# A change to a kernel

A Trainium2 kernel in Tile for eight cores. Each change is traced through the code before it is run; then its result is given, and at the end why.

## The inputs

From the reference program:

~~~python
D_MODEL = 2048
BATCH = 1
SEQ = 256
DEPTH = 1
MIX_W = D_MODEL // 2
DIFF_HEADS = 8
DIFF_HEAD_DIM = MIX_W // DIFF_HEADS // 2
DIFF_V_DIM = 2 * DIFF_HEAD_DIM
CONV_CH = MIX_W
CONV_WIDTH = 31
RET_HEADS = 8
RET_HEAD_DIM = MIX_W // RET_HEADS
N_BRANCH = 3
XATTN_HEADS = 4
XATTN_HEAD_DIM = D_MODEL // XATTN_HEADS
MEM_TOKENS = 256
FFN_HIDDEN = -(-8 * D_MODEL // (3 * 256)) * 256
ROPE_THETA = 10000.0
Q_BLOCK = 128
RET_CHUNK = 128
EPS = 1e-6
NEG_INF = -1e30
IN_SPLITS = [MIX_W, MIX_W, MIX_W,
             2 * CONV_CH,
             MIX_W, MIX_W, MIX_W, MIX_W,
             N_BRANCH * D_MODEL]
IN_COLS = sum(IN_SPLITS)
kernel_name = "hybrid_diffattn_conformer_retention_block"
_drawn_inputs = setup_float32
def setup_float32(seed: int = 0) -> dict:
    key = jax.random.key(0)
    ks = jax.random.split(key, 24)
    f32 = jnp.float32
    def nrm(k, shape, fan_in):
        return jax.random.normal(k, shape, f32) * fan_in ** -0.5
    def gain(k, shape):
        return 1.0 + 0.02 * jax.random.normal(k, shape, f32)
    return {
        "x": jax.random.normal(ks[0], (BATCH, SEQ, D_MODEL), f32),
        "mem": jax.random.normal(ks[1], (BATCH, MEM_TOKENS, D_MODEL), f32),
        "norm_mix": gain(ks[2], (DEPTH, D_MODEL)),
        "w_in": nrm(ks[3], (DEPTH, D_MODEL, IN_COLS), D_MODEL),
        "diff_lambda": 0.1 * jax.random.normal(ks[4], (DEPTH, 4, DIFF_HEAD_DIM), f32),
        "diff_subln": gain(ks[5], (DEPTH, DIFF_V_DIM)),
        "conv_w": nrm(ks[6], (DEPTH, CONV_WIDTH, CONV_CH), CONV_WIDTH),
        "conv_b": 0.02 * jax.random.normal(ks[7], (DEPTH, CONV_CH), f32),
        "conv_ln_g": gain(ks[8], (DEPTH, CONV_CH)),
        "conv_ln_b": 0.02 * jax.random.normal(ks[9], (DEPTH, CONV_CH), f32),
        "ret_gn_g": gain(ks[10], (DEPTH, MIX_W)),
        "w_branch": nrm(ks[11], (DEPTH, N_BRANCH, MIX_W, D_MODEL), MIX_W),
        "w_out": nrm(ks[12], (DEPTH, D_MODEL, D_MODEL), D_MODEL),
        "norm_xattn": gain(ks[13], (DEPTH, D_MODEL)),
        "norm_mem": gain(ks[14], (DEPTH, D_MODEL)),
        "xattn_wq": nrm(ks[15], (DEPTH, D_MODEL, D_MODEL), D_MODEL),
        "xattn_wkv": nrm(ks[16], (DEPTH, D_MODEL, 2 * D_MODEL), D_MODEL),
        "xattn_wo": nrm(ks[17], (DEPTH, D_MODEL, D_MODEL), D_MODEL),
        "norm_ffn": gain(ks[18], (DEPTH, D_MODEL)),
        "ffn_w13": nrm(ks[19], (DEPTH, D_MODEL, 2 * FFN_HIDDEN), D_MODEL),
        "ffn_w2": nrm(ks[20], (DEPTH, FFN_HIDDEN, D_MODEL), FFN_HIDDEN),
        "norm_final": gain(ks[21], (D_MODEL,)),
    }
def setup_float32(seed=0):
    import zlib
    import numpy as np
    out = dict(_drawn_inputs(seed))
    spreads = {}
    factors = {'norm_mix': 2.689,
     'diff_lambda': 8.0,
     'diff_subln': 5.912,
     'conv_b': 4.267,
     'conv_ln_g': 8.0,
     'conv_ln_b': 8.0,
     'ret_gn_g': 8.0,
     'norm_xattn': 8.0,
     'norm_mem': 8.0,
     'norm_ffn': 12.021,
     'norm_final': 7.615}
    for name, (base, spread) in spreads.items():
        noise = np.random.default_rng([zlib.crc32(name.encode()), seed]).standard_normal(out[name].shape)
        drawn = base * np.exp(spread * noise) if base else spread * noise
        out[name] = __import__('jax').numpy.asarray(drawn.astype(out[name].dtype))
    for name, factor in factors.items():
        out[name] = (out[name] * factor).astype(out[name].dtype)
    return out
def setup_inputs():
    return {k: jnp.asarray(v).astype(jnp.bfloat16) for k, v in setup_float32(0).items()}
~~~

## The kernel

This version passes the check below. Parts that the changes do not touch are left out, as marked.

~~~python
import math
import numpy as np
import ml_dtypes
import concourse.bass as bass
import concourse.tile as tile
from concourse import mybir
from concourse.replica_groups import get_cc_xor_peer_info
BF = mybir.dt.bfloat16
HF = mybir.dt.float16
F32 = mybir.dt.float32
ALU = mybir.AluOpType
ACTF = mybir.ActivationFunctionType
AX = mybir.AxisListType
GROUPS = [list(range(8))]
# ... lines 15 to 32 left out
def _tables():
# ... lines 34 to 54 left out
    packed = bf(np.concatenate([rot(32, 2), rot(64, 1), mask], 1))
# ... lines 56 to 64 left out
    return bf(ident), packed, trig, dec.reshape(1024, 256).astype(np.float16)
def kernel(tc, ins, outs):
    nc = tc.nc
    out = outs[0]
# ... lines 69 to 72 left out
    dec_d = nc.inline_tensor(decn, name="c_decay")
    pid = nc.sync.partition_id()
    pid_pe = nc.tensor.partition_id()
    pid_dve = nc.vector.partition_id()
    x = ins["x"]
    mem = ins["mem"]
    w_in = ins["w_in"]
    OFF = {'wca': 0, 'wcb': 4096, 'wrq': 8192, 'wrk': 12288, 'wtk': 16384, 'wdq': 28672, 'wdk': 32768, 'wg0': 36864, 'wg1': 45056, 'wg2': 53248, 'w13': 0, 'aa0': 45056, 'wkv': 61440, 'wo': 61440, 'gfin': 69632, 'aT0': 73728, 'aT1': 75264, 'wb': 77824, 'aa1': 77824, 'xt': 90112, 'memt': 90112, 'x1a0': 90112, 'x1a1': 94336, 'diag': 98560, 'mT': 98560, 'oa0': 98560, 'oa1': 102656, 'xT': 106752, 'o0': 106752, 'o1': 110848, 'wq': 114944, 'wout': 131328, 'w2': 114944, 'x_junk': 139520, 'm_junk': 151808, 'yall': 139520, 'x2a0': 139520, 'x2a1': 143744, 'mga0': 151808, 'mga1': 156032, 'cst': 151808, 'csta': 153856, 'fa0': 151808, 'fa1': 156032, 'tabs': 160256, 'packed': 164352, 'x10': 164352, 'x11': 165376, 'mgd0': 166400, 'rgs': 167168, 'yc': 168192, 'u': 169216, 'rq_o': 169792, 'rk_o': 170304, 'dq_o': 170816, 'dk_o': 171328, 'x20': 167168, 'x21': 168192, 'x2h0': 169216, 'x2h1': 169728, 'x2l0': 170240, 'x2l1': 170752, 'oT0': 171264, 'x1p0': 57344, 'x1p1': 57888, 'x2p0': 58432, 'x2p1': 58976, 'fp0': 59520, 'fp1': 60064, 'fact0': 90112, 'fth00': 98560, 'fth01': 99968, 'fact1': 94336, 'fth10': 101376, 'fth11': 102784, 'cmu': 155904, 'xn': 114944, 'mn': 0, 'kh': 160256, 'vh': 162304, 'wsrc': 151808}
    from contextlib import ExitStack
    with ExitStack() as st:
        P_ = st.enter_context(tc.tile_pool(name="main", bufs=1))
        BIG = st.enter_context(tc.tile_pool(name="big", bufs=1))
        class P:
            @staticmethod
            def tile(shape, dtype, name):
                if name in OFF:
                    return BIG.tile(shape, dtype, name=name, offset=OFF[name])
                return P_.tile(shape, dtype, name=name)
        st.enter_context(tc.manual_schedule(engines={mybir.EngineType.PE, mybir.EngineType.Pool}))
        WK = st.enter_context(tc.tile_pool(name="wk", bufs=2))
        nhalf = P.tile([128, 4], F32, name="nhalf")
        nc.gpsimd.memset(nhalf[:], -0.5)
        def rsq(dst, src):
            nc.gpsimd.tensor_tensor(dst, src, nhalf[0:src.shape[0], 0:src.shape[1]], op=ALU.pow)
        PS = st.enter_context(tc.tile_pool(name="ps", bufs=1, space=bass.MemoryType.PSUM))
        def psA(shape, name, dtype=F32):
            return PS.tile(shape, dtype, name=name, tag="A", bufs=4)
        def psB(shape, name, dtype=F32):
            return PS.tile(shape, dtype, name=name, tag="B", bufs=2)
# ... lines 102 to 112 stand in the diff
            loads.append(d)
            return d
        xt = P.tile([128, 2, 2048], BF, name="xt")
        for t in range(2):
            load(xt[:, t, :], x[0, t * 128:(t + 1) * 128, :])
# ... lines 118 to 120 left out
        nc.scalar.dma_start(out=gv[0:16, :], in_=ins["norm_mix"][0, :].rearrange("(k p) -> k p", p=128))
        nc.scalar.dma_start(out=gv[16:32, :], in_=ins["norm_mem"][0, :].rearrange("(k p) -> k p", p=128))
        def colload(dst, col0, width, halves=2):
            ks = 16 // halves
            for hh in range(halves):
                load(
                    dst[:, hh * ks:(hh + 1) * ks, :],
                    w_in[0, hh * ks * 128:(hh + 1) * ks * 128, bass.ds(pid * width + col0, width)]
                    .rearrange("(k p) c -> p k c", p=128),
                )
        wca = P.tile([128, 16, 128], BF, name="wca"); colload(wca[:], 3072, 128)
        wcb = P.tile([128, 16, 128], BF, name="wcb"); colload(wcb[:], 4096, 128)
        wg = []
        def gload(b):
            w_ = P.tile([128, 16, 256], BF, name=f"wg{b}")
            colload(w_[:], 9216 + b * 2048, 256)
            wg.append(w_)
# ... lines 138 to 147 left out
        packed = P.tile([128, 384], BF, name="packed")
        nc.sync.dma_start(out=packed[:], in_=packed_d[:, :])
        rotd, rotr, mask = packed[:, 0:128], packed[:, 128:256], packed[:, 256:384]
        wrq = P.tile([128, 16, 128], BF, name="wrq"); colload(wrq[:], 5120, 128)
        tabs = P.tile([128, 4, 256], HF, name="tabs")
        nc.sync.dma_start(out=tabs[:].rearrange("p a b -> p (a b)"), in_=trig_d[:, :])
        wrk = P.tile([128, 16, 128], BF, name="wrk"); colload(wrk[:], 6144, 128)
# ... lines 155 to 162 left out
        wtk = P.tile([128, 16, 384], BF, name="wtk")
# ... lines 164 to 166 left out
        wdq = P.tile([128, 16, 128], BF, name="wdq"); colload(wdq[:], 0, 128)
        wdk = P.tile([128, 16, 128], BF, name="wdk"); colload(wdk[:], 1024, 128)
        def rms_norm(src, name, dve_tiles=0):
            ss = P.tile([128, 2], F32, name=f"{name}_ss")
            rc = P.tile([128, 2], F32, name=f"{name}_rc")
            s2 = P.tile([128, 2], F32, name=f"{name}_s2")
            junk = P.tile([128, 2048], BF, name=f"{name}_junk")
            sn = P.tile([128, 2, 2048], HF, name=f"{name}n")
            for t in range(2):
                if t < dve_tiles:
                    nc.scalar.activation(junk[:, 0:1024], src[:, t, 0:1024], ACTF.Square, scale=2048 ** -0.5, accum_out=ss[:, t:t + 1])
                    nc.vector.scalar_tensor_tensor(junk[:, 1024:2048], in0=src[:, t, 1024:2048], scalar=1.0 / 2048, in1=src[:, t, 1024:2048],
                                                   op0=ALU.mult, op1=ALU.mult, accum_out=s2[:, t:t + 1])
                    nc.vector.tensor_scalar(rc[:, t:t + 1], ss[:, t:t + 1], s2[:, t:t + 1], EPS, op0=ALU.add, op1=ALU.add)
                else:
                    nc.scalar.activation(junk[:], src[:, t, :], ACTF.Square, scale=2048 ** -0.5, accum_out=ss[:, t:t + 1])
                    nc.vector.tensor_scalar(rc[:, t:t + 1], ss[:, t:t + 1], EPS, None, op0=ALU.add)
                rsq(rc[:, t:t + 1], rc[:, t:t + 1])
                nc.vector.tensor_scalar(sn[:, t, :], src[:, t, :], rc[:, t:t + 1], None, op0=ALU.mult)
            return sn, rc
# ... lines 187 to 205 left out
        wsrc = P.tile([128, 256], HF, name="wsrc")
        nc.vector.memset(wsrc[:], 0.0)
        def warm(n, name):
            p = psC([128, 256], name)
            for i in range(n):
                nc.tensor.matmul(p[:], lhsT=wsrc[:, 0:128], rhs=wsrc[:], start=True, stop=True)
        warm(40, "warm0")
        xn, rx = rms_norm(xt, "x", 1)
# ... lines 214 to 217 left out
        xT = rms_T(xn, 0, "x")
        gload(2)
        memt = P.tile([128, 2, 2048], BF, name="memt")
        for t in range(2):
            load(memt[:, t, :], mem[0, t * 128:(t + 1) * 128, :])
        xs = P.tile([128, 2, 256], BF, name="xs")
        load(xs[:], x[0, :, bass.ds(pid * 256, 256)].rearrange("(t p) c -> p t c", p=128))
        wkv = P.tile([128, 16, 512], BF, name="wkv")
        for s in range(2):
            load(wkv[:, :, s * 256:(s + 1) * 256],
                 ins["xattn_wkv"][0, :, bass.ds(pid * 256 + s * 2048, 256)].rearrange("(k p) c -> p k c", p=128))
        wb = P.tile([128, 3, 8, 256], BF, name="wb")
        for b in range(3):
            load(wb[:, b], ins["w_branch"][0, b, :, :].rearrange("(k p) c -> p k c", p=128))
        def kload(dst, src, pieces=2):
            ks = 16 // pieces
            for hh in range(pieces):
                load(dst[:, hh * ks:(hh + 1) * ks, :],
# ... lines 236 to 245 stand in the diff
                nc.tensor.matmul(p[:], lhsT=w_[:, k, c0:c0 + 128], rhs=xT[:, k, :], start=k == 0, stop=k == 15)
            return p
        def rope_raw(p, name):
            raw = WK.tile([128, 256], HF, name=f"{name}_raw", tag="b", bufs=5)
            nc.scalar.copy(raw[:], p[:])
            return raw
        def rope_fin(p, raw, rotm, ti, name):
            pr_ = psB([128, 256], f"{name}_rot")
            nc.tensor.matmul(pr_[:], lhsT=rotm, rhs=raw[:], start=True, stop=True)
            t1 = WK.tile([128, 256], F32, name=f"{name}_t1", tag="f", bufs=10)
            nc.vector.tensor_tensor(t1[:], p[:], tabs[:, ti, :], op=ALU.mult)
            t2 = WK.tile([128, 256], F32, name=f"{name}_t2", tag="f", bufs=10)
            nc.vector.tensor_tensor(t2[:], pr_[:], tabs[:, ti + 1, :], op=ALU.mult)
            o = P.tile([128, 256], HF, name=f"{name}_o")
            nc.vector.tensor_tensor(o[:], t1[:], t2[:], op=ALU.add)
            return o
        pca = projT(wca, 0, "pca")
        can = WK.tile([128, 256], F32, name="can", tag="f", bufs=10)
        nc.scalar.activation(can[:], pca[:], ACTF.Copy, scale=0.5)
        pcb = projT(wcb, 0, "pcb")
        cth = WK.tile([128, 256], F32, name="cth", tag="f", bufs=10)
        nc.scalar.activation(cth[:], pcb[:], ACTF.Tanh, scale=0.5)
        u = P.tile([128, 286], HF, name="u")
        nc.vector.memset(u[:, 0:30], 0.0)
        nc.vector.scalar_tensor_tensor(u[:, 30:286], in0=cth[:], scalar=1.0, in1=can[:], op0=ALU.add, op1=ALU.mult)
        gth = P.tile([128, 3, 2, 256], HF, name="gth")
        def gate(b, c):
            p = projT(wg[b], c * 128, f"pg{b}{c}")
            nc.scalar.activation(gth[:, b, c, :], p[:], ACTF.Tanh, scale=0.5)
# ... lines 275 to 296 left out
        nc.vector.scalar_tensor_tensor(nlam[:], in0=le[:, 1:2], scalar=-0.2, in1=le[:, 0:1], op0=ALU.add, op1=ALU.subtract)
        diag = P.tile([128, 31, 128], BF, name="diag")
        for k in range(31):
            eng = nc.gpsimd if k % 4 == 0 else nc.vector
            eng.tensor_scalar(diag[:, k, :], ident[:], scol[:, k:k + 1], None, op0=ALU.mult)
        gate(0, 1)
        prq = projT(wrq, 0, "prq")
        rqraw = rope_raw(prq, "rq")
        pconv = psB([128, 256], "pconv")
        for k in range(31):
            nc.tensor.matmul(pconv[:], lhsT=diag[:, k, :], rhs=u[:, k:k + 256], start=k == 0, stop=k == 30)
        yc = P.tile([128, 256], F32, name="yc")
        nc.vector.tensor_scalar(yc[:], pconv[:], scol[:, 31:32], None, op0=ALU.add)
        ycb = WK.tile([128, 2, 256], HF, name="ycb", bufs=1)
        nc.scalar.activation(ycb[:, 0, :], pconv[:], ACTF.Identity, bias=scol[:, 31:32])
        nc.scalar.activation(ycb[:, 1, :], pconv[:], ACTF.Square, bias=scol[:, 31:32])
        rqT = rope_fin(prq, rqraw, rotr, 2, "rq")
        prk = projT(wrk, 0, "prk")
        rkraw = rope_raw(prk, "rk")
        pst = psB([128, 4], "pst")
        for i in range(4):
            nc.tensor.matmul(pst[:, i:i + 1], lhsT=ycb[:, i // 2, (i % 2) * 128:(i % 2 + 1) * 128], rhs=ones[:, 0:1], start=True, stop=True)
# ... lines 319 to 325 stand in the diff
        def tk(t):
            p = psA([128, 384], f"ptk{t}")
            for k in range(16):
                nc.tensor.matmul(p[:], lhsT=xT[:, k, t * 128:(t + 1) * 128], rhs=wtk[:, k, :], start=k == 0, stop=k == 15)
# ... lines 330 to 333 left out
            nc.vector.scalar_tensor_tensor(rgs[:, t, :], in0=th[:], scalar=1.0, in1=p[:, 128:256], op0=ALU.add, op1=ALU.mult)
        yrT = P.tile([128, 256], HF, name="yrT")
        def ret_scores(t):
            sc = []
            for kb in range(t + 1):
                p = psB([128, 128], f"prs{t}{kb}")
                nc.tensor.matmul(p[:], lhsT=rkT[:, kb * 128:(kb + 1) * 128], rhs=rqT[:, t * 128:(t + 1) * 128], start=True, stop=True)
                s_ = WK.tile([128, 128], HF, name=f"rsc{t}{kb}", tag=f"rsc{kb}")
                d0 = 0 if kb == t else 128
                nc.vector.tensor_tensor(s_[:], p[:], dec[:, d0:d0 + 128], op=ALU.mult)
                sc.append(s_)
            return sc
        def ret_out(t, sc):
            py = psB([128, 128], f"pry{t}")
            for kb in range(t + 1):
                nc.tensor.matmul(py[:], lhsT=sc[kb][:], rhs=rv[:, kb, :], start=kb == 0, stop=kb == t)
            bs = WK.tile([128, 6], F32, name=f"rbs{t}", tag="rbs")
            nc.vector.bn_stats(bs[:], py[:])
            ba = WK.tile([128, 2], F32, name=f"rba{t}", tag="rba")
            nc.vector.bn_aggr(ba[:], bs[:])
            rs = WK.tile([128, 1], F32, name=f"rrs{t}", tag="rrs")
            nc.vector.tensor_scalar(rs[:], ba[:, 1:2], EPS, None, op0=ALU.add)
            rsq(rs[:], rs[:])
            yn = WK.tile([128, 128], F32, name=f"ryn{t}", tag="ryn")
            nc.vector.tensor_scalar(yn[:], py[:], ba[:, 0:1], rs[:], op0=ALU.subtract, op1=ALU.mult)
            yb_ = WK.tile([128, 128], HF, name=f"ryb{t}", tag="ryb")
            nc.vector.scalar_tensor_tensor(yb_[:], in0=yn[:], scalar=0.5, in1=rgs[:, t, :], op0=ALU.mult, op1=ALU.mult)
            return yb_
        def ret_T(t, yb_):
            pT = psC([128, 128], f"pryT{t}", HF)
            nc.tensor.transpose(pT[:], yb_[:], ident16[:])
            nc.scalar.activation(yrT[:, t * 128:(t + 1) * 128], pT[:], ACTF.Copy, scale=scol[:, 34:35])
        gate(1, 0)
        rkT = rope_fin(prk, rkraw, rotr, 2, "rk")
        gate(1, 1)
# ... lines 369 to 390 stand in the diff
        cm2 = WK.tile([128, 2], F32, name="cm2")
        nc.vector.tensor_tensor(cm2[:], csm[:, 0:2], csm[:, 0:2], op=ALU.mult)
# ... lines 393 to 398 stand in the diff
            ps = []
            for m in range(2):
                p = psB([128, 256], f"pds{t}{m}")
                sl = slice(m * 64, m * 64 + 64)
                if t == 1:
                    nc.tensor.matmul(p[:, 0:128], lhsT=dqT[sl, 128:256], rhs=dkT[sl, 0:128], start=True, stop=True)
                nc.tensor.matmul(p[:, t * 128:kw], lhsT=dqT[sl, t * 128:kw], rhs=dkT[sl, t * 128:kw], start=True, stop=False)
                nc.tensor.matmul(p[:, t * 128:kw], lhsT=ident[:], rhs=mask, start=False, stop=True)
                ps.append(p)
            es, coef = [], []
            for m in range(2):
                p = ps[m]
                mx = WK.tile([128, 1], F32, name=f"dmx{t}{m}", tag=f"dmx{m}")
                nc.vector.tensor_reduce(mx[:], p[:, 0:kw], axis=AX.X, op=ALU.max)
# ... lines 413 to 417 left out
                es.append(e)
                coef.append(sm)
            nc.vector.tensor_tensor(coef[1][:], coef[1][:], nlam[:], op=ALU.mult)
            nc.vector.tensor_scalar(es[1][:, 0:kw], es[1][:, 0:kw], coef[1][:], None, op0=ALU.mult)
            w_ = WK.tile([128, 256], HF, name=f"dw{t}", tag="b", bufs=5)
            nc.vector.scalar_tensor_tensor(w_[:, 0:kw], in0=es[0][:, 0:kw], scalar=coef[0][:], in1=es[1][:, 0:kw], op0=ALU.mult, op1=ALU.add)
            return w_
        def diff_T(t, w_):
            kw = (t + 1) * 128
            pT = psC([128, 256], f"pdwT{t}", HF)
            for kb in range(t + 1):
                nc.tensor.transpose(pT[:, kb * 128:(kb + 1) * 128], w_[:, kb * 128:(kb + 1) * 128], ident16[:])
            wT = WK.tile([128, 256], HF, name=f"dwT{t}", tag="b", bufs=5)
            nc.vector.tensor_copy(wT[:, 0:kw], pT[:, 0:kw])
            return wT
        def diff_out(t, wT):
# ... lines 434 to 439 left out
            nc.vector.tensor_scalar(s2[:], s2[:], 1.0 / 128, EPS, op0=ALU.mult, op1=ALU.add)
            rsq(s2[:], s2[:])
            yn = WK.tile([128, 128], HF, name=f"dyn{t}", tag="dyn")
            nc.vector.tensor_scalar(yn[:], py[:], s2[:], None, op0=ALU.mult)
            return yn
        def diff_fin(t, yn):
# ... lines 446 to 462 stand in the diff
        def kv_k(c):
            p = psA([128, 256], f"pk{c}")
            for k in range(16):
                nc.tensor.matmul(p[:], lhsT=wkv[:, k, c * 128:(c + 1) * 128], rhs=mT[:, k, :], start=k == 0, stop=k == 15)
            nc.vector.tensor_copy(kvs[:, c, :], p[:])
        def kv_v(t):
            p = psA([128, 256], f"pv{t}")
            for k in range(16):
                nc.tensor.matmul(p[:], lhsT=mT[:, k, t * 128:(t + 1) * 128], rhs=wkv[:, k, 256:512], start=k == 0, stop=k == 15)
            nc.scalar.copy(kvs[:, 2 + t, :], p[:])
# ... lines 473 to 476 left out
        cmu = P.tile([128, 2, 256], F32, name="cmu")
        nc.scalar.copy(cmu[:].rearrange("p a b -> p (a b)"), pcs[:])
        ycn = WK.tile([128, 256], F32, name="ycn", tag="f", bufs=10)
        nc.vector.tensor_tensor(ycn[:], yc[:], cmu[:, 0, :], op=ALU.subtract)
        nc.vector.tensor_tensor(ycn[:], ycn[:], cmu[:, 1, :], op=ALU.mult)
        zh = WK.tile([128, 256], F32, name="zh", tag="f", bufs=10)
        nc.vector.tensor_scalar(zh[:], ycn[:], lnh[:, 0:1], lnh[:, 1:2], op0=ALU.mult, op1=ALU.add)
        zth = WK.tile([128, 256], F32, name="zth", tag="f", bufs=10)
# ... lines 485 to 497 stand in the diff
        yn1 = diff_out(1, wT1)
# ... lines 499 to 506 stand in the diff
                load(w13[:, hh * 2:(hh + 1) * 2, s * HID:(s + 1) * HID],
                     ins["ffn_w13"][0, hh * 256:(hh + 1) * 256, bass.ds(pid * HID + s * 5632, HID)]
                     .rearrange("(k p) c -> p k c", p=128))
        par_pe = pid_pe % 2
        PW = 264
        def pack_pre(pay, val, gcols, name, scale=None):
            sq = WK.tile([128, 2, 128], BF, name=f"{name}_sq", tag="b", bufs=5)
            nc.scalar.activation(sq[:], val, ACTF.Square)
            for c in range(2):
                if scale is None:
                    nc.vector.tensor_scalar(pay[:, c * 128:(c + 1) * 128], val[:, c, :], gcols[:, c:c + 1], None, op0=ALU.mult)
                else:
                    nc.vector.scalar_tensor_tensor(pay[:, c * 128:(c + 1) * 128], in0=val[:, c, :], scalar=gcols[:, c:c + 1], in1=scale, op0=ALU.mult, op1=ALU.mult)
            return sq
        def pack_post(pay, sq, name):
# ... lines 522 to 524 left out
            nc.vector.tensor_copy(pay[:, 256:258].bitcast(F32), p[:])
        def branch(t):
            ts_ = slice(t * 128, (t + 1) * 128)
            ms = []
            for b in (1, 2, 0):
                p = psA([128, 2, 128], f"pbr{t}{b}")
                for c in range(2):
                    for R in range(8):
                        nc.tensor.matmul(p[:, c, :], lhsT=wb[:, b, R, c * 128:(c + 1) * 128], rhs=yall[:, b, R, ts_], start=R == 0, stop=R == 7)
                m = WK.tile([128, 2, 128], F32, name=f"mg{t}{b}", tag="f", bufs=10)
                nc.vector.scalar_tensor_tensor(m[:], in0=gth[:, b, :, ts_], scalar=1.0, in1=p[:], op0=ALU.add, op1=ALU.mult)
                ms.append(m)
# ... lines 537 to 545 stand in the diff
            for c in range(2):
                if c == 1 and mid:
                    mid()
                for k in range(16):
                    nc.tensor.matmul(p[:, c, :], lhsT=wout[:, k, c * 128:(c + 1) * 128], rhs=mga[:, k // 2, (k % 2) * 128:(k % 2 + 1) * 128], start=k == 0, stop=k == 15)
            x1 = P.tile([128, 2, 128], F32, name=f"x1{t}")
            nc.vector.scalar_tensor_tensor(x1[:], in0=p[:], scalar=0.5, in1=xres[:, :, ts_], op0=ALU.mult, op1=ALU.add)
            pay = P.tile([128, PW], HF, name=f"x1p{t}")
            nc.vector.memset(pay[:, 256:PW], 0.0)
            sq = pack_pre(pay, x1, scol[:, 36:38], f"x1{t}", rxm[:, ts_])
# ... lines 556 to 564 stand in the diff
                for k in range(16):
                    nc.tensor.matmul(pq[:, d, :], lhsT=wq[:, k, d * 128:(d + 1) * 128],
                                     rhs=x1a[:, k // 2, bass.ds(par_pe * 64 + (k % 2) * 128, 64)], start=k == 0, stop=k == 15)
            qT = WK.tile([128, 4, 64], HF, name=f"qT{t}", tag="b", bufs=5)
            nc.scalar.copy(qT[:], pq[:])
            ss = WK.tile([128, 1], F32, name=f"xss{t}", tag="xss")
            nc.vector.tensor_reduce(ss[:], x1a[:, :, 256:258].bitcast(F32).rearrange("p r o -> p (r o)"), axis=AX.X, op=ALU.add)
            nc.vector.tensor_scalar(ss[:], ss[:], rc2[:, t:t + 1], rce[:, t:t + 1], op0=ALU.mult, op1=ALU.add)
            psel = psB([64, 1], f"psel{t}")
            nc.tensor.matmul(psel[:], lhsT=sel[:], rhs=ss[:], start=True, stop=True)
# ... lines 575 to 578 left out
        def scores(t, qT, sc):
            p = psB([64, 256], f"pxs{t}")
            for d in range(4):
                nc.tensor.matmul(p[:], lhsT=qT[:, d, :], rhs=PAIR[0][:, d // 2, d % 2, :], start=d == 0, stop=d == 3)
            mx = WK.tile([64, 1], F32, name=f"xmx{t}", tag="xmx")
            nc.vector.tensor_reduce(mx[:], p[:], axis=AX.X, op=ALU.max)
            nc.vector.scalar_tensor_tensor(mx[:], in0=mx[:], scalar=-1.0, in1=sc[:], op0=ALU.mult, op1=ALU.mult)
# ... lines 586 to 589 left out
            pn = WK.tile([64, 256], HF, name=f"xpn{t}", tag="b", bufs=5)
            nc.vector.tensor_scalar(pn[:], e[:], sm[:], None, op0=ALU.mult)
            return pn
        def pT_(t, pn):
            pT = psC([128, 2, 64], f"pxT{t}", HF)
            for mt in range(2):
                nc.tensor.transpose(pT[:, mt, :], pn[:, mt * 128:(mt + 1) * 128], ident16[0:64, 0:64])
            wT = WK.tile([128, 2, 64], HF, name=f"xwT{t}", tag="b", bufs=5)
            nc.vector.tensor_copy(wT[:], pT[:])
            return wT
        def pv(t, wT):
            po = psB([128, 4, 64], f"pxo{t}")
            for d in range(4):
                for mt in range(2):
# ... lines 604 to 612 stand in the diff
                if c == 1 and mid:
                    mid()
                for k in range(16):
                    h, d = k // 4, k % 4
                    nc.tensor.matmul(p[:, c, :].rearrange("p (a b) -> p a b", a=2), lhsT=wo[:, k, c * 128:(c + 1) * 128],
                                     rhs=oa[:, 2 * h:2 * h + 2, d, :], start=k == 0, stop=k == 15)
            x2 = P.tile([128, 2, 128], F32, name=f"x2{t}")
            nc.vector.tensor_tensor(x2[:], p[:], x1[:], op=ALU.add)
            pay = P.tile([128, PW], BF, name=f"x2p{t}")
            nc.vector.memset(pay[:, 256:PW], 0.0)
            sq = pack_pre(pay, x2, scol[:, 38:40], f"x2{t}")
# ... lines 624 to 636 stand in the diff
            r = WK.tile([128, 2], F32, name=f"fr{t}", tag="fr")
            nc.vector.tensor_scalar(ss[:], ss[:], 4.0 / 2048, 4 * EPS, op0=ALU.mult, op1=ALU.add)
            rsq(r[:, 0:1], ss[:])
            nc.vector.scalar_tensor_tensor(r[:, 1:2], in0=r[:, 0:1], scalar=2.0, in1=r[:, 0:1], op0=ALU.mult, op1=ALU.mult)
            act = P.tile([128, 768], BF, name=f"fact{t}")
            nc.vector.memset(act[:, HID:768], 0.0)
            for hh in range(2):
                if hh == 1 and mid:
                    mid()
                pp = []
                for s in range(2):
                    p = psA([128, 352], f"pf{t}{hh}{s}")
                    for k in range(16):
                        nc.tensor.matmul(p[:], lhsT=x2a[:, k // 2, (k % 2) * 128:(k % 2 + 1) * 128],
                                         rhs=w13[:, k, s * HID + hh * 352:s * HID + (hh + 1) * 352], start=k == 0, stop=k == 15)
                    pp.append(p)
                th = P.tile([128, 352], F32, name=f"fth{t}{hh}")
                nc.scalar.activation(th[:], pp[0][:], ACTF.Tanh, scale=r[:, 0:1])
                nc.vector.scalar_tensor_tensor(th[:], in0=th[:], scalar=1.0, in1=pp[0][:], op0=ALU.add, op1=ALU.mult)
                nc.vector.scalar_tensor_tensor(act[:, hh * 352:(hh + 1) * 352], in0=pp[1][:], scalar=r[:, 1:2], in1=th[:], op0=ALU.mult, op1=ALU.mult)
            return act
        def act_send(t, act):
            aT = P.tile([128, 6, 128], BF, name=f"aT{t}")
            pT = psC([128, 6, 128], f"pfT{t}", BF)
            for j in range(6):
# ... lines 662 to 670 stand in the diff
                for c in range(2):
                    nc.tensor.matmul(p[:, c * 128:(c + 1) * 128], lhsT=v[:, c, :], rhs=ident[:], start=i == 0 and c == 0, stop=False, skip_group_check=True)
            for R in range(8):
                if R == 1 and mid:
                    mid()
                for j in range(6):
                    nc.tensor.matmul(p[:], lhsT=aa[:, R, j, :], rhs=w2[:, R, j, :], start=False, stop=(R == 7 and j == 5), skip_group_check=True)
            pay = P.tile([128, PW], BF, name=f"fp{t}")
            nc.vector.memset(pay[:, 256:PW], 0.0)
# ... lines 680 to 695 stand in the diff
        nc.vector.tensor_copy(sel[:], identf[:, bass.ds((pid_dve % 2) * 64, 64)])
        rcm = P.tile([128, 2], F32, name="rcm")
        nc.vector.tensor_scalar_min(rcm[:], rx[:], 1.0)
        rc2 = P.tile([128, 2], F32, name="rc2")
        nc.vector.tensor_tensor(rc2[:], rcm[:], rcm[:], op=ALU.mult)
# ... lines 701 to 708 left out
        xres = P.tile([128, 2, 256], F32, name="xres")
        pr = psC([128, 2, 256], "pr", BF)
        for c in range(2):
# ... lines 712 to 729 stand in the diff
        pn[0] = scores(0, *qs[0])
# ... lines 731 to 746 stand in the diff
            if R < 7:
                load(w2[:, R], ins["ffn_w2"][0, R * HID:R * HID + 768, :].rearrange("(k p) c -> p k c", p=128))
            else:
                load(w2[:, R, 0:5, :], ins["ffn_w2"][0, R * HID:R * HID + 640, :].rearrange("(k p) c -> p k c", p=128))
# ... lines 751 to 760 stand in the diff
~~~

## The check

Each version is built for the chip and then run in the instruction-level simulator with its race detector on. The run must end, and the outputs must be finite and agree with the reference within bounds. A version can fail by a data race, a semaphore race, a deadlock, NaN or inf, wrong values, a read of memory that it has not written, or a refusal by the build. The simulator fills memory that was never written with NaN and refuses most reads of bytes that still belong to an earlier tile. Tile gives a tile its slot at its first write; tiles of one tag take their slots in the order in which the code first writes them, while other ready work may be reordered; a deadlock over slots is found when the kernel is built. The race detector takes semaphore waits and drains, with what follows from them, as order. Queue order serves between TensorE's matmuls and transposes, except in the row-tile case below; on another engine it does not order a compute instruction's write after an earlier compute instruction's read, whatever the distance. It also counts as data races, when nothing orders them, two engines on one PSUM bank and 32-partition quadrant, reads included; two matmuls from different row tiles of one tiling mode into one bank and quadrant; and two Pool instructions in which different Q7 cores both read or both write the same 16 partitions, the cores being counted from each operand's start partition. A wait on an engine's compute instruction covers its earlier compute instructions. Most reads of SBUF or PSUM bytes last written under another tensor's name are refused, padding included.

## Change 1, to the kernel above

~~~diff
--- before.py
+++ after.py
@@ -102,11 +102,12 @@
         def psC(shape, name, dtype=F32):
             return PS.tile(shape, dtype, name=name, tag="C", bufs=2)
         loads = []
+        depth = [3]
         def load(dst, src):
             d = nc.sync.dma_start(out=dst, in_=src)
-            if len(loads) >= 3:
+            if len(loads) >= depth[0]:
                 tc.add_manual_dep(
-                    d.ins, loads[-3].ins.name,
+                    d.ins, loads[-depth[0]].ins.name,
                     mybir.DependencyInfo(mybir.DependencyClass.Sync, mybir.DependencyReason.DATA),
                     reason="pace",
                 )
@@ -236,10 +237,22 @@
                      src[hh * ks * 128:(hh + 1) * ks * 128, :].rearrange("(k p) c -> p k c", p=128))
         wout = P.tile([128, 16, 256], BF, name="wout"); kload(wout[:], ins["w_out"][0, :, :])
         wq = P.tile([128, 16, 512], BF, name="wq"); kload(wq[:], ins["xattn_wq"][0, :, :], 4)
-        def ag(dst, src, pattern, stream):
-            with tc.collective(replica_groups=GROUPS, shared_outs=[dst], sems=1, stream=stream) as cc:
-                inc = cc.remote_dma_broadcast_einops(dst, src, remote_sem=cc.sems[0], repeat=pattern)
-                cc.wait_inc(cc.sems[0], inc, acquire=[dst])
+        class Exchange:
+            def __init__(self, outs, stream):
+                self.ctx = tc.collective(replica_groups=GROUPS, shared_outs=outs, sems=len(outs), stream=stream)
+                self.cc = self.ctx.__enter__()
+            def gather(self, i, dst, src):
+                inc = self.cc.remote_dma_broadcast_einops(dst, src, remote_sem=self.cc.sems[i], repeat="R p f -> S p R f")
+                self.cc.wait_inc(self.cc.sems[i], inc, acquire=[dst])
+            def swap(self, i, dst, mine):
+                for arm in tc.SwitchCoreId([mybir.EngineType.Pool], n=128):
+                    par = arm.logical % 2
+                    peer = get_cc_xor_peer_info(arm.logical, 1)
+                    self.cc.remote_dma(dst[:, par], mine, remote_sem=self.cc.sems[i], pid=peer.peer_pid,
+                                       routing_id=peer.peer_routing_id, dma_engine_mask=peer.peer_dma_mask)
+                    self.cc.wait_inc(self.cc.sems[i], bin(peer.peer_dma_mask).count("1"), acquire=[dst[:, 1 - par]])
+            def close(self):
+                self.ctx.__exit__(None, None, None)
         def projT(w_, c0, name):
             p = psA([128, 256], name)
             for k in range(16):
@@ -319,7 +332,9 @@
         cst = P.tile([128, 4], F32, name="cst")
         nc.vector.tensor_copy(cst[:], pst[:])
         csta = P.tile([128, 8, 4], F32, name="csta")
-        ag(csta[:], cst[:], "R p f -> S p R f", "cst")
+        xc = Exchange([csta[:]], "c")
+        xc.gather(0, csta[:], cst[:])
+        xc.close()
         rv = P.tile([128, 2, 128], HF, name="rv")
         dv = P.tile([128, 2, 128], HF, name="dv")
         rgs = P.tile([128, 2, 128], F32, name="rgs")
@@ -369,22 +384,14 @@
         tk(0)
         tk(1)
         yall = P.tile([128, 3, 8, 256], HF, name="yall")
+        PAIR = [P.tile([128, 2, 2, 256], HF, name=n) for n in ("kh", "vh")]
+        kvs = P.tile([128, 4, 256], HF, name="kvs")
+        xy = Exchange([yall[:, 0], yall[:, 1], yall[:, 2], PAIR[0][:], PAIR[1][:]], "y")
         rsc0 = ret_scores(0)
+        mn, rm = rms_norm(memt, "m")
         pdq = projT(wdq, 0, "pdq")
         dqraw = rope_raw(pdq, "dq")
         rsc1 = ret_scores(1)
-        ryb0 = ret_out(0, rsc0)
-        pdk = projT(wdk, 0, "pdk")
-        dkraw = rope_raw(pdk, "dk")
-        ryb1 = ret_out(1, rsc1)
-        mn, rm = rms_norm(memt, "m")
-        dqT = rope_fin(pdq, dqraw, rotd, 0, "dq")
-        gate(2, 0)
-        dkT = rope_fin(pdk, dkraw, rotd, 0, "dk")
-        ret_T(0, ryb0)
-        gate(2, 1)
-        ret_T(1, ryb1)
-        ag(yall[:, 2], yrT[:], "R p f -> S p R f", "yr")
         csm = WK.tile([128, 4], F32, name="csm")
         nc.vector.tensor_reduce(csm[:], csta[:].rearrange("p r f -> p f r"), axis=AX.X, op=ALU.add)
         nc.vector.tensor_scalar(csm[:], csm[:], 1.0 / 1024, None, op0=ALU.mult)
@@ -393,6 +400,17 @@
         nc.vector.tensor_tensor(csm[:, 2:4], csm[:, 2:4], cm2[:], op=ALU.subtract)
         nc.vector.tensor_scalar(csm[:, 2:4], csm[:, 2:4], 0.0, EPS, op0=ALU.max, op1=ALU.add)
         rsq(csm[:, 2:4], csm[:, 2:4])
+        ryb0 = ret_out(0, rsc0)
+        pdk = projT(wdk, 0, "pdk")
+        dkraw = rope_raw(pdk, "dk")
+        ryb1 = ret_out(1, rsc1)
+        dqT = rope_fin(pdq, dqraw, rotd, 0, "dq")
+        gate(2, 0)
+        dkT = rope_fin(pdk, dkraw, rotd, 0, "dk")
+        ret_T(0, ryb0)
+        gate(2, 1)
+        ret_T(1, ryb1)
+        xy.gather(2, yall[:, 2], yrT[:])
         yaT = P.tile([128, 256], HF, name="yaT")
         def diff_scores(t):
             kw = (t + 1) * 128
@@ -446,17 +464,6 @@
             pT2 = psC([128, 128], f"pdyT{t}", HF)
             nc.tensor.transpose(pT2[:], yn[:], ident16[:])
             nc.scalar.activation(yaT[:, t * 128:(t + 1) * 128], pT2[:], ACTF.Copy, scale=sub8[:])
-        PAIR = [P.tile([128, 2, 2, 256], HF, name=n) for n in ("kh", "vh")]
-        kvs = P.tile([128, 4, 256], HF, name="kvs")
-        def pair_exchange(i):
-            dst, mine = PAIR[i], kvs[:, 2 * i:2 * i + 2, :]
-            with tc.collective(replica_groups=GROUPS, shared_outs=[dst[:]], sems=1, stream=f"kv{i}") as cc:
-                for arm in tc.SwitchCoreId([mybir.EngineType.Pool], n=128):
-                    par = arm.logical % 2
-                    peer = get_cc_xor_peer_info(arm.logical, 1)
-                    cc.remote_dma(dst[:, par], mine, remote_sem=cc.sems[0], pid=peer.peer_pid,
-                                  routing_id=peer.peer_routing_id, dma_engine_mask=peer.peer_dma_mask)
-                    cc.wait_inc(cc.sems[0], bin(peer.peer_dma_mask).count("1"), acquire=[dst[:, 1 - par]])
         def own_half(i):
             nc.vector.tensor_copy(PAIR[i][:, bass.ds(pid_dve % 2, 1)].rearrange("p r a b -> p (r a b)"),
                                   kvs[:, 2 * i:2 * i + 2, :].rearrange("p a b -> p (a b)"))
@@ -485,13 +492,13 @@
         nc.scalar.activation(zth[:], zh[:], ACTF.Tanh)
         ybT = P.tile([128, 256], HF, name="ybT")
         nc.vector.scalar_tensor_tensor(ybT[:], in0=zth[:], scalar=1.0, in1=zh[:], op0=ALU.add, op1=ALU.mult)
-        ag(yall[:, 1], ybT[:], "R p f -> S p R f", "yb")
+        xy.gather(1, yall[:, 1], ybT[:])
         mT = rms_T(mn, 16, "m")
         kv_k(0)
         dw1 = diff_scores(1)
         wT0 = diff_T(0, dw0)
         kv_k(1)
-        pair_exchange(0)
+        xy.swap(3, PAIR[0], kvs[:, 0:2, :])
         yn0 = diff_out(0, wT0)
         wT1 = diff_T(1, dw1)
         kv_v(0)
@@ -499,8 +506,9 @@
         diff_fin(0, yn0)
         kv_v(1)
         diff_fin(1, yn1)
-        ag(yall[:, 0], yaT[:], "R p f -> S p R f", "ya")
-        pair_exchange(1)
+        xy.gather(0, yall[:, 0], yaT[:])
+        xy.swap(4, PAIR[1], kvs[:, 2:4, :])
+        xy.close()
         w13 = P.tile([128, 16, 2 * HID], BF, name="w13")
         for hh in range(8):
             for s in range(2):
@@ -537,9 +545,7 @@
             nc.vector.tensor_tensor(ms[0][:], ms[0][:], ms[1][:], op=ALU.add)
             mg = P.tile([128, 2, 128], HF, name=f"mgd{t}")
             nc.vector.tensor_tensor(mg[:], ms[0][:], ms[2][:], op=ALU.add)
-            mga = P.tile([128, 8, 256], HF, name=f"mga{t}")
-            ag(mga[:], mg[:].rearrange("p a b -> p (a b)"), "R p f -> S p R f", f"s{t}")
-            return mga
+            xm.gather(t, mga[t][:], mg[:].rearrange("p a b -> p (a b)"))
         def wout_mm(t, mga, mid=None):
             ts_ = slice(t * 128, (t + 1) * 128)
             p = psA([128, 2, 128], f"pwo{t}")
@@ -556,9 +562,7 @@
             return x1, pay, sq
         def x1_send(t, pay, sq):
             pack_post(pay, sq, f"x1{t}")
-            x1a = P.tile([128, 8, PW], HF, name=f"x1a{t}")
-            ag(x1a[:].bitcast(F32), pay[:].bitcast(F32), "R p f -> S p R f", f"s{t}")
-            return x1a
+            x1x.gather(t, x1a[t][:].bitcast(F32), pay[:].bitcast(F32))
         def q_mm(t, x1a):
             pq = psA([128, 4, 64], f"pq{t}")
             for d in range(4):
@@ -604,9 +608,7 @@
                     nc.tensor.matmul(po[:, d, :], lhsT=PAIR[1][:, d // 2, mt, (d % 2) * 128:(d % 2 + 1) * 128], rhs=wT[:, mt, :], start=mt == 0, stop=mt == 1)
             oT = P.tile([128, 4, 64], HF, name=f"oT{t}")
             nc.vector.tensor_copy(oT[:], po[:])
-            oa = P.tile([128, 8, 4, 64], HF, name=f"oa{t}")
-            ag(oa[:].rearrange("p r a b -> p r (a b)"), oT[:].rearrange("p a b -> p (a b)"), "R p f -> S p R f", f"s{t}")
-            return oa
+            ox.gather(t, oa[t][:].rearrange("p r a b -> p r (a b)"), oT[:].rearrange("p a b -> p (a b)"))
         def wo_mm(t, oa, x1, mid=None):
             p = psA([128, 2, 128], f"pxwo{t}")
             for c in range(2):
@@ -624,13 +626,12 @@
             return x2, pay, sq
         def x2_send(t, x2, pay, sq):
             pack_post(pay, sq, f"x2{t}")
-            x2a = P.tile([128, 8, PW], BF, name=f"x2a{t}")
-            ag(x2a[:].bitcast(F32), pay[:].bitcast(F32), "R p f -> S p R f", f"s{t}")
+            x2x.gather(t, x2a[t][:].bitcast(F32), pay[:].bitcast(F32))
             hi = P.tile([128, 2, 128], BF, name=f"x2h{t}")
             nc.scalar.copy(hi[:], x2[:])
             lo = P.tile([128, 2, 128], BF, name=f"x2l{t}")
             nc.vector.tensor_tensor(lo[:], x2[:], hi[:], op=ALU.subtract)
-            return x2a, hi, lo
+            return x2a[t], hi, lo
         def ffn1(t, x2a, mid=None):
             ss = WK.tile([128, 1], F32, name=f"fss{t}", tag="fss")
             nc.vector.tensor_reduce(ss[:], x2a[:, :, 256:258].bitcast(F32).rearrange("p r o -> p (r o)"), axis=AX.X, op=ALU.add)
@@ -662,9 +663,7 @@
                 nc.tensor.transpose(pT[:, j, :], act[:, j * 128:(j + 1) * 128], ident[:])
             nc.vector.tensor_copy(aT[:, 0:3, :], pT[:, 0:3, :])
             nc.scalar.copy(aT[:, 3:6, :], pT[:, 3:6, :])
-            aa = P.tile([128, 8, 6, 128], BF, name=f"aa{t}")
-            ag(aa[:].rearrange("p r a b -> p r (a b)"), aT[:].rearrange("p a b -> p (a b)"), "R p f -> S p R f", f"s{t}")
-            return aa
+            ax.gather(t, aa[t][:].rearrange("p r a b -> p r (a b)"), aT[:].rearrange("p a b -> p (a b)"))
         def ffn2(t, aa, hi, lo, mid=None):
             p = psA([128, 256], f"pf2{t}")
             for i, v in enumerate((hi, lo)):
@@ -680,16 +679,15 @@
             nc.vector.tensor_tensor(pay[:, 0:256], p[:], gfin[:], op=ALU.mult)
             jk = WK.tile([128, 256], F32, name=f"fjk{t}", tag="f", bufs=10)
             nc.scalar.activation(jk[:], p[:], ACTF.Square, accum_out=pay[:, 256:258].bitcast(F32))
-            fa = P.tile([128, 8, PW], BF, name=f"fa{t}")
-            ag(fa[:].bitcast(F32), pay[:].bitcast(F32), "R p f -> S p R f", f"s{t}")
+            final[0].gather(t, fa[t][:].bitcast(F32), pay[:].bitcast(F32))
             ss = WK.tile([128, 1], F32, name=f"gss{t}", tag="gss")
-            nc.vector.tensor_reduce(ss[:], fa[:, :, 256:258].bitcast(F32).rearrange("p r o -> p (r o)"), axis=AX.X, op=ALU.add)
+            nc.vector.tensor_reduce(ss[:], fa[t][:, :, 256:258].bitcast(F32).rearrange("p r o -> p (r o)"), axis=AX.X, op=ALU.add)
             nc.vector.tensor_scalar(ss[:], ss[:], 1.0 / 2048, EPS, op0=ALU.mult, op1=ALU.add)
             rsq(ss[:], ss[:])
             o = P.tile([128, 8, 256], BF, name=f"o{t}")
             for q4 in range(2):
                 sl = slice(q4 * 4, q4 * 4 + 4)
-                nc.vector.tensor_scalar(o[:, sl, :], fa[:, sl, 0:256], ss[:], None, op0=ALU.mult)
+                nc.vector.tensor_scalar(o[:, sl, :], fa[t][:, sl, 0:256], ss[:], None, op0=ALU.mult)
                 nc.sync.dma_start(out=out[0, t * 128:(t + 1) * 128, q4 * 1024:(q4 + 1) * 1024],
                                   in_=o[:, sl, :].rearrange("p a b -> p (a b)"))
         sel = P.tile([128, 64], F32, name="sel")
@@ -712,18 +710,25 @@
             for t in range(2):
                 nc.tensor.transpose(pr[:, c, t * 128:(t + 1) * 128], xs[:, t, c * 128:(c + 1) * 128], ident[:])
         nc.vector.tensor_copy(xres[:], pr[:])
-        mga = [branch(0)]
+        mga = [P.tile([128, 8, 256], HF, name=f"mga{t}") for t in range(2)]
+        xm = Exchange([mga[0][:], mga[1][:]], "m")
+        branch(0)
         own_half(0)
-        mga.append(branch(1))
+        branch(1)
         own_half(1)
+        xm.close()
         x1s = [None, None]
-        x1a = [None, None]
+        x1a = [P.tile([128, 8, PW], HF, name=f"x1a{t}") for t in range(2)]
+        x1x = Exchange([x1a[0][:], x1a[1][:]], "x")
         def send1(t):
-            x1a[t] = x1_send(t, x1s[t][1], x1s[t][2])
+            x1_send(t, x1s[t][1], x1s[t][2])
         x1s[0] = wout_mm(0, mga[0])
         x1s[1] = wout_mm(1, mga[1], lambda: send1(0))
         wo = P.tile([128, 16, 256], BF, name="wo"); kload(wo[:], ins["xattn_wo"][0, :, :])
         send1(1)
+        x1x.close()
+        oa = [P.tile([128, 8, 4, 64], HF, name=f"oa{t}") for t in range(2)]
+        ox = Exchange([oa[0][:], oa[1][:]], "o")
         qs = [None, None]
         pn = [None, None]
         qs[0] = q_mm(0, x1a[0])
@@ -731,16 +736,19 @@
         qs[1] = q_mm(1, x1a[1])
         wT_0 = pT_(0, pn[0])
         pn[1] = scores(1, *qs[1])
-        oa = [None, None]
-        oa[0] = pv(0, wT_0)
-        oa[1] = pv(1, pT_(1, pn[1]))
+        pv(0, wT_0)
+        pv(1, pT_(1, pn[1]))
+        ox.close()
         x2s = [None, None]
         r2 = [None, None]
+        x2a = [P.tile([128, 8, PW], BF, name=f"x2a{t}") for t in range(2)]
+        x2x = Exchange([x2a[0][:], x2a[1][:]], "x")
         def send2(t):
             r2[t] = x2_send(t, *x2s[t])
         x2s[0] = wo_mm(0, oa[0], x1s[0][0])
         x2s[1] = wo_mm(1, oa[1], x1s[1][0], lambda: send2(0))
         send2(1)
+        x2x.close()
         gfin = P.tile([128, 256], BF, name="gfin")
         w2 = P.tile([128, 8, 6, 256], BF, name="w2")
         for R in range(8):
@@ -751,10 +759,16 @@
                 load(w2[0:64, R, 5, :], ins["ffn_w2"][0, R * HID + 640:(R + 1) * HID, :])
                 load(w2[64:128, R, 5, :], ins["ffn_w2"][0, 0:64, :])
         load(gfin[:], ins["norm_final"][bass.ds(pid * 256, 256)].unsqueeze(0).broadcast_to([128, 256]))
-        aa = [None, None]
-        def send3(t, act):
-            aa[t] = act_send(t, act)
+        aa = [P.tile([128, 8, 6, 128], BF, name=f"aa{t}") for t in range(2)]
+        ax = Exchange([aa[0][:], aa[1][:]], "a")
         act0 = ffn1(0, r2[0][0])
-        act1 = ffn1(1, r2[1][0], lambda: send3(0, act0))
-        ffn2(0, aa[0], r2[0][1], r2[0][2], lambda: send3(1, act1))
+        act1 = ffn1(1, r2[1][0], lambda: act_send(0, act0))
+        fa = [P.tile([128, 8, PW], BF, name=f"fa{t}") for t in range(2)]
+        final = []
+        def send3():
+            act_send(1, act1)
+            ax.close()
+            final.append(Exchange([fa[0][:], fa[1][:]], "x"))
+        ffn2(0, aa[0], r2[0][1], r2[0][2], send3)
         ffn2(1, aa[1], r2[1][1], r2[1][2])
+        final[0].close()
~~~

### Trace

1. The hunks in order:
- `load` takes its pace from `depth[0]`.
- `ag` and `pair_exchange` give way to `Exchange`, which enters a collective in `__init__` and issues transfers through `gather` and `swap`.
- The `cst` gather becomes `xc`, sem 0.
- `PAIR` ("kh", "vh") and `kvs` move up, and `xy` opens after `tk(1)` over three `yall` slices, kh and vh, with five sems. `rms_norm(memt)` and the csm block move ahead of `ret_out(0)`.
- The yr, yb and ya gathers and the two swaps use `xy`, which closes after `swap(4, ...)`.
- mga, x1a, oa, x2a, aa and fa become pairs of tiles under `xm`, `x1x`, `ox`, `x2x`, `ax` and `final[0]`.

2. Pace. `depth = [3]` makes `loads[-depth[0]]` equal to `loads[-3]`. No printed line changes it, so the loads are paced as before.

3. Semaphores in `Exchange`. `xc` uses sem 0 of 1. `xy` uses sem 2 (yr), 1 (yb), 3 (kh), 0 (ya) and 4 (vh), each once. Each later pair uses sems 0 and 1 once, by `t`. Is there a wait that two increments can meet? No sem carries two transfers inside one collective. Stream "x" is reused by `x1x`, `x2x` and `final[0]`, but each is closed before the next opens. This closes on `x1x.close()`, `x2x.close()` and `ax.close()`.

4. Swap operands. `dst[:, par]` with `dst=PAIR[0]` is [128,2,256] HF, and `kvs[:, 0:2, :]` has the same shape. The acquire names the other half, and `own_half` writes the own half later, after `xy.close()`. Shapes agree.

5. Moved norm. `m_junk` is [128,2048] BF, 4096 bytes at 151808, so 151808 to 155904. `csta` is 128 bytes at 153856, inside it. `rms_norm(memt)` stands in the text before `tensor_reduce(csm[:], csta...)`. Must m_junk wait for a later read? Its first write is on ScalarE and the reduce is on VectorE. Neither engine is in `manual_schedule(engines={PE, Pool})`, so the reduce may be ordered ahead of it. The reduce needs only the `xc` gather, which is earlier on Pool. The two m `rsq` calls and the csm `rsq` follow on Pool in that order, and none feeds the reduce. No cycle here.

6. What the early opening of `xy` claims. `shared_outs` are buffers that peers write remotely. A core must tell its peers that those bytes are free before they write, so entering the collective has to follow the last use of whatever occupies them. The addresses are:
- yall: 3*8*256*2 = 12288 bytes at 139520, ending at 151808. x_junk lies there and its last access is in `rms_norm(xt)`, so it is free.
- kh: 2*2*256*2 = 2048 bytes at 160256, ending at 162304.
- tabs: 4*256*2 = 2048 bytes at 160256, ending at 162304.
- vh: 162304 to 164352, ending where packed begins.
So kh and tabs are the same bytes.

7. Who still reads tabs? `rope_fin` has `nc.vector.tensor_tensor(t1[:], p[:], tabs[:, ti, :], ...)` and reads `tabs[:, ti + 1, :]`. The calls for rq and rk come before `xy` opens. The calls for dq and dk (`ti` = 0) come after it. In the earlier version kh was first claimed in `pair_exchange(0)`, after `kv_k(1)`, when both calls were past. Now the opening of `xy` must wait for tabs to be released, which means after `dkT = rope_fin(...)`.

8. Can VectorE run those two ropes first, as in step 5? That depends on what they need. Pool follows program order: opening of `xy`, m rsq twice, csm rsq, the `ret_out(0)` rsq, the `ret_out(1)` rsq. If the opening stands on Pool, which issues these collectives (`SwitchCoreId([mybir.EngineType.Pool])`), every later rsq stands behind it.

9. What the dq rope needs. It takes `pr_ = psB(...)`, tag B with `bufs=2`. First writes of tag B from here are prs00, prs10, prs11, pry0, pry1, dq_rot, dk_rot. The three prs tiles are freed by `tensor_tensor(s_[:], p[:], dec...)`. Then pry0 and pry1 hold both slots when dq_rot comes.

10. When is pry0 released? Its last reader is `nc.vector.tensor_scalar(yn[:], py[:], ba[:, 0:1], rs[:], ...)`, and `rs` comes from `rsq(rs[:], rs[:])` on Pool; pry1 is alike. So dq_rot, a TensorE matmul in manual order, needs a Pool rsq that stands behind the opening of `xy`.

11. The loop: opening of `xy` waits for tabs' release; release waits for the dq and dk ropes on VectorE; these wait for dq_rot; dq_rot waits for a B slot; the slot waits for the `ret_out` rsq; the rsq waits on Pool behind the opening. Could reordering break it? PE and Pool are fixed, and VectorE has no other source for `rs`. It closes on every schedule, provided the opening claims kh in Pool order. How the collective's entry is lowered is not printed; the Trainium skill does not say.

12. Remaining openings:
- `xm`: mga0 and mga1 cover m_junk, csta and cmu, whose readers are earlier in the text.
- `x1x`: x1a lies on memt, read by the m norm.
- `ox`: oa0 and oa1 (98560 to 106752) lie on diag and mT, last read by `kv_v(1)`.
- `x2x`: x2a lies on yall, last read by `branch(1)`.
- `ax`: aa0 (45056 to 57344) lies on wg1 and wg2, read by gates; aa1 lies on wb, read by `branch`.
- `final[0]`: fa lies on mga, read by `wout_mm`.
None has a later reader of the old bytes; kh alone does.

13. Weighing. Semaphores, shapes and the later overlays hold. The riskiest access is the claim on kh at the opening of `xy` while tabs still has two ropes to serve, with Pool in program order and two B slots tied to Pool's rsq. The forecast is a slot deadlock found at build; the doubt is whether entry claims its outputs there.

Verdict before the run: it deadlocks (chance of passing: 24 in 100).

### Result

The version deadlocked.

~~~text
concourse.bass_interp.DeadlockException: Deadlock detected!
Tile kh_626 (needed by I-630, InstRemoteDMABroadcastHostgenTriggerAnt from kernel.py::243) is waiting for a slot of tag 'offset=160256 bytes=2048 bufs=1 align_bytes=32' of pool 'big' (bufs=1); all of that tag's slots are held by tabs_147.
Tile x1p0_1737 (needed by I-1738, InstMemset from kernel.py::560) is waiting for a slot of tag 'offset=57344 bytes=544 bufs=1 align_bytes=32' of pool 'big' (bufs=1); live tiles on the bytes of that tag's free slots: wg2_282.
Tile x1p1_1784 (needed by I-1785, InstMemset from kernel.py::560) is waiting for a slot of tag 'offset=57888 bytes=544 bufs=1 align_bytes=32' of pool 'big' (bufs=1); live tiles on the bytes of that tag's free slots: wg2_282.
Tile x2p0_2057 (needed by I-2058, InstMemset from kernel.py::624) is waiting for a slot of tag 'offset=58432 bytes=544 bufs=1 align_bytes=32' of pool 'big' (bufs=1); live tiles on the bytes of that tag's free slots: wg2_282.
Tile x2p1_2108 (needed by I-2109, InstMemset from kernel.py::624) is waiting for a slot of tag 'offset=58976 bytes=544 bufs=1 align_bytes=32' of pool 'big' (bufs=1); live tiles on the bytes of that tag's free slots: wg2_282.
Tile fp0_2391 (needed by I-2392, InstMemset from kernel.py::678) is waiting for a slot of tag 'offset=59520 bytes=544 bufs=1 align_bytes=32' of pool 'big' (bufs=1); live tiles on the bytes of that tag's free slots: wg2_282.
Tile fp1_2460 (needed by I-2461, InstMemset from kernel.py::678) is waiting for a slot of tag 'offset=60064 bytes=544 bufs=1 align_bytes=32' of pool 'big' (bufs=1); live tiles on the bytes of that tag's free slots: wg2_282.
Tile dq_rot_730 (needed by I-731, InstMatmult from kernel.py::267) is waiting for a slot of tag 'B' of pool 'ps' (bufs=2); all of that tag's slots are held by pry0_684, pry1_716.
If the tiles on a line above must be live at the same time, raise bufs= for their tag or give some of them another tag.
[cut]
~~~

## Trying a fix

Steps 6 to 11 found it: the message has `kh_626` (I-630, line 243) held off by `tabs_147`, and `dq_rot_730` by `pry0_684` and `pry1_716`. The opening of `xy` must follow `dkT`. The `wg2_282` lines are consequences; the message is cut.

~~~diff
--- before.py
+++ after.py
@@ -387,5 +387,4 @@
         PAIR = [P.tile([128, 2, 2, 256], HF, name=n) for n in ("kh", "vh")]
         kvs = P.tile([128, 4, 256], HF, name="kvs")
-        xy = Exchange([yall[:, 0], yall[:, 1], yall[:, 2], PAIR[0][:], PAIR[1][:]], "y")
         rsc0 = ret_scores(0)
         mn, rm = rms_norm(memt, "m")
@@ -408,4 +407,5 @@
         gate(2, 0)
         dkT = rope_fin(pdk, dkraw, rotd, 0, "dk")
+        xy = Exchange([yall[:, 0], yall[:, 1], yall[:, 2], PAIR[0][:], PAIR[1][:]], "y")
         ret_T(0, ryb0)
         gate(2, 1)
~~~

Both `ret_out` rsq calls now precede the opening on Pool, so pry0 and pry1 free their B slots, the dq and dk ropes finish, and `tabs` is released before `kh` is claimed. All transfers of `xy` still follow its opening. No bytes or semaphores are added. What remains is a fault that the deadlock hid, such as a semaphore race where stream "x" is reused; the later openings overlay only dead tiles, so passing is likelier than not. Chance of passing: 72 in 100.

The patched version passed the check.

The run confirms that opening `xy` after the `dkT` line clears the loop. The patched version was not run on a chip. It cures the fault and keeps the shared collective, but gives up opening it ahead of the retention scores, the m norm and the csm block. "The opening of `xy` must follow `dkT`" is too strong as a rule for its place in the code. To break this loop it is enough that the `rsq` calls of both `ret_out` stand ahead of the opening on Pool: the opening may then wait there for `tabs`, because the two ropes need nothing behind it. Separate bytes for kh and tabs in `OFF` are another place to mend. The first of these two was not run.

## Why change 1 failed

Entering a collective claims its `shared_outs`, and a tile placed over another one's bytes waits for that tile's last use. The first half comes from the message, the second is how Tile treats overlapping offsets. Before the change the shared address was safe, because `pair_exchange(0)` opened its collective after both ropes.

On a chip. The build stops while the instructions are being ordered, so no program exists and nothing reaches a chip.

The trace in hindsight. The forecast before the first run was right, and steps 6 to 11 decided it. The links through the ropes and through the Pool `rsq` are read from the code. Step 8's "If the opening stands on Pool" and step 11's "provided the opening claims kh in Pool order" rested on an unprinted lowering; the message settles that the entry claims kh, and the loop and its disappearance in the patched version bear out the Pool order.

One slip, in step 3: "This closes on `x1x.close()`, `x2x.close()` and `ax.close()`". `ax` has stream "a", so only the first two close a stream "x" collective. The conclusion stands.

The sums for m_junk, csta, yall, kh, tabs and aa0 recount correctly. Step 12 cites no later reader for the other openings, and the patched version passed with all of them where the change put them. No second fault showed.

To carry over. When a collective is opened earlier than its first transfer, check for every buffer in `shared_outs` which tile shares its bytes at that point, and whether that tile's remaining readers need work queued behind the opening on an engine in manual order.
